# A change to a kernel

A Trainium2 kernel in raw Bass. Each change is traced through the code before it is run; then its result is given, and at the end why.

## The inputs

From the reference program:

~~~python
D_MODEL = 2048
BATCH = 1
SEQ = 256
DEPTH = 2
DEC_BATCH = 8
DEC_SEQ = 8
PAST_LEN = 2048
PAGE_SIZE = 128
N_EVEN = (DEPTH + 1) // 2
N_ODD = DEPTH // 2
ATTN_HEADS = 16
KV_HEADS = 4
HEAD_DIM = 64
GQA_GROUP = ATTN_HEADS // KV_HEADS
ATTN_WIDTH = ATTN_HEADS * HEAD_DIM
KV_WIDTH = KV_HEADS * HEAD_DIM
WINDOW = 128
HGRN_DK = 128
HGRN_DV = 128
HGRN_HEADS = (D_MODEL // 2) // HGRN_DK
HGRN_WIDTH = HGRN_HEADS * HGRN_DK
HGRN_VWIDTH = HGRN_HEADS * HGRN_DV
HGRN_CHUNK = 64
CONV_WIDTH = D_MODEL
CONV_K = 3
EVEN_IN = 2 * ATTN_WIDTH + 2 * KV_WIDTH + 2 * HGRN_WIDTH + 2 * HGRN_VWIDTH
EVEN_MIX = ATTN_WIDTH + HGRN_VWIDTH
ODD_IN = 4 * CONV_WIDTH
RMS_EPS = 1e-6
MASK_VALUE = -1e30
MIN_FORGET = 1e-20
kernel_name = 'hybrid_swa_hgrn2_shortconv_step'
_drawn_inputs = setup_inputs
def setup_inputs(seed: int = 0) -> dict:
    key = jax.random.key(seed)
    k = jax.random.split(key, 21)
    f32 = jnp.float32
    def nrm(kk, shape, scale):
        return jax.random.normal(kk, shape, f32) * scale
    return {
        'x_prompt': nrm(k[0], (BATCH, SEQ, D_MODEL), 1.0),
        'x_sample': nrm(k[1], (DEC_BATCH, DEC_SEQ, D_MODEL), 1.0),
        'cache_k': nrm(k[2], (N_EVEN, DEC_BATCH, WINDOW, KV_HEADS, HEAD_DIM), 1.0),
        'cache_v': nrm(k[3], (N_EVEN, DEC_BATCH, WINDOW, KV_HEADS, HEAD_DIM), 1.0),
        'state_hgrn': nrm(k[4], (N_EVEN, DEC_BATCH, HGRN_HEADS, HGRN_DK, HGRN_DV), 0.5),
        'state_conv': nrm(k[5], (N_ODD, DEC_BATCH, CONV_K - 1, CONV_WIDTH), 1.0),
        'c_prompt': nrm(k[6], (BATCH, D_MODEL), 1.0),
        'c_sample': nrm(k[7], (DEC_BATCH, D_MODEL), 1.0),
        'norm_w': 1.0 + nrm(k[8], (DEPTH, D_MODEL), 0.02),
        'ada_w': nrm(k[9], (DEPTH, D_MODEL, 3 * D_MODEL), 0.5 * D_MODEL ** -0.5),
        'ada_b': nrm(k[10], (DEPTH, 3 * D_MODEL), 0.02),
        'even_w_in': nrm(k[11], (N_EVEN, D_MODEL, EVEN_IN), D_MODEL ** -0.5),
        'even_w_out': nrm(k[12], (N_EVEN, EVEN_MIX, D_MODEL), EVEN_MIX ** -0.5),
        'q_norm_w': 1.0 + nrm(k[13], (N_EVEN, HEAD_DIM), 0.02),
        'k_norm_w': 1.0 + nrm(k[14], (N_EVEN, HEAD_DIM), 0.02),
        'attn_sinks': nrm(k[15], (N_EVEN, ATTN_HEADS), 0.5),
        'hgrn_lb_logits': nrm(k[16], (N_EVEN, HGRN_WIDTH), 0.5),
        'hgrn_norm_w': 1.0 + nrm(k[17], (N_EVEN, HGRN_DV), 0.02),
        'odd_w_in': nrm(k[18], (N_ODD, D_MODEL, ODD_IN), D_MODEL ** -0.5),
        'odd_conv_w': nrm(k[19], (N_ODD, CONV_K, CONV_WIDTH), CONV_K ** -0.5),
        'odd_w_out': nrm(k[20], (N_ODD, CONV_WIDTH, D_MODEL), CONV_WIDTH ** -0.5),
    }
def setup_inputs(seed=0):
    import zlib
    import numpy as np
    out = dict(_drawn_inputs(seed))
    spreads = {}
    factors = {'q_norm_w': 42.924, 'k_norm_w': 8.572, 'attn_sinks': 64.0, 'hgrn_norm_w': 24.144}
    for name, (base, spread) in spreads.items():
        noise = np.random.default_rng([zlib.crc32(name.encode()), seed]).standard_normal(out[name].shape)
        drawn = base * np.exp(spread * noise) if base else spread * noise
        out[name] = __import__('jax').numpy.asarray(drawn.astype(out[name].dtype))
    for name, factor in factors.items():
        out[name] = (out[name] * factor).astype(out[name].dtype)
    return out
~~~

## The kernel

This version passes the check below. Parts that the changes do not touch are left out, as marked.

~~~python
from contextlib import ExitStack
import concourse.bass as bass
from concourse import mybir
F32 = mybir.dt.float32
F32R = mybir.dt.float32r
ALU = mybir.AluOpType
ACT = mybir.ActivationFunctionType
AX = mybir.AxisListType
ds = bass.ds
P = 128
D = 2048
KC = D // P
SEQ, NB, NJ = 256, 8, 8
NS = NB * NJ
T = SEQ + NS
NSEQ = 1 + NB
UC = 256
QK = 4
HEADS, KVH, HD, WIN = 16, 4, 64, 128
HH, DK = 8, 128
# ... lines 21 to 24 left out
U_KV, U_Q, U_QB, U_F, U_I, U_ZA, U_ZB, U_OUT0, U_IN1, U_OUT1 = 0, 2, 6, 10, 14, 18, 22, 26, 34, 66
U_END = 74
C_Q, C_K, C_V, C_QB, C_S, C_KB, C_I, C_Z = 0, 8, 10, 12, 20, 28, 36, 44
C_END = 60
C_X0 = C_Z
C_X1 = 0
# ... lines 31 to 36 stand in the diff
    def __call__(self, ins):
        ins.then_inc(self.sem, 1)
        self.n += 1
        return ins
    def settle(self):
        self.eng.wait_ge(self.sem, self.n if self.reg is None else self.reg * self.per + self.n)
    def enter(self, reg, per):
        self.reg, self.per, self.start = reg, per, self.n
    def leave(self, times):
        assert self.n - self.start == self.per, (self.n - self.start, self.per)
        self.n = self.start + self.per * times
        self.reg = None
def hybrid_step_kernel(nc, a, o):
    ctx = ExitStack()
    def sem(name):
        return ctx.enter_context(nc.semaphore(name))
# ... lines 53 to 62 left out
    raw = sb("raw", [P, 4, QK, UC])
    wh = sb("wh", [P, 4, QK, UC], F32R)
    o_wl = at[0]
    wl = sb("wl", [P, 4, QK, UC], F32R)
    adaw2 = sb("adaw2", [P, 4, QK, UC], F32, o_wl)
    o_adaw = at[0]
    adaw = sb("adaw", [P, 4, QK, UC])
    o_h = at[0]
    hh = sb("hh", [P, KC, T], F32R)
    hl = sb("hl", [P, KC, T], F32R)
    o_acts = at[0]
    acts = sb("acts", [P, C_END, T])
# ... lines 75 to 87 left out
    cond = sb("cond", [P, KC, 32])
    mods = sb("mods", [P, 96, NSEQ])
# ... lines 90 to 102 left out
    adab = vecs[:, 0:96]
# ... lines 104 to 107 left out
    qn, kn, hn = (vecs[:, V2 + 88 + n:V2 + 89 + n] for n in range(3))
# ... lines 109 to 148 left out
    bank = [ctx.enter_context(nc.psum_tensor(f"bank{n}", [P, 512], F32)) for n in range(4)]
    pproj = ctx.enter_context(nc.psum_tensor("pproj", [P, 4, 512], F32))
    s_wq = [sem(f"w_landed{n}") for n in range(4)]
    s_aq = [sem(f"ada_landed{n}") for n in range(4)]
    s_aq2 = [sem(f"ada2_landed{n}") for n in range(4)]
    h_nrm, h_aff = sem("h_normed"), sem("h_affine")
    s_cst, s_vec, s_xin, s_cin, s_scin = (sem(x) for x in ("const_landed", "vec_landed", "x_landed", "c_landed", "sc_landed"))
    hi_ready, lo_ready, quarter_used = (sem(x) for x in ("hi_ready", "lo_ready", "quarter_used"))
    h_sq, xc_new, lb_exp = sem("squared"), sem("x1_written"), sem("lb_exp")
    hp_out = sem("prompt_state_stored")
    bank_free = [sem("bank_free0"), sem("bank_free1")]
    h_hi, h_ready, hb_ready = sem("h_hi"), sem("h_ready"), sem("hb_ready")
    ada_used, ada_out, ada_sel, mod_done = (sem(x) for x in ("ada_used", "ada_out", "ada_sel", "mod_done"))
    pool_s, dve_s, act_s = sem("pool_steps"), sem("dve_steps"), sem("act_steps")
    consts = sem("consts")
    s_tp, s_tpe = sem("start_transposed"), sem("start_evacuated")
    vecs_done = sem("vecs_done")
    csig, cond_done = sem("csig"), sem("cond_done")
# ... lines 167 to 179 left out
    g_sc, g_st, g_u, g_s, g_o, g_osq, g_sum, g_ms, g_y, g_g, g_x = (
# ... lines 181 to 185 left out
    s0_in, hs_out, g_vz = [sem(f"s0_landed{n}") for n in range(3)], sem("state_stored"), sem("hg_vz")
# ... lines 187 to 192 left out
    w_in0, w_out0 = wview(a["even_w_in"][0]), wview(a["even_w_out"][0])
    w_in1, w_out1 = wview(a["odd_w_in"][0]), wview(a["odd_w_out"][0])
# ... lines 195 to 208 stand in the diff
            return
        with eng.Fori(0, n) as i:
            for s, per in steps:
                s.enter(i, per)
            body(i)
        for s, _ in steps:
            s.leave(n)
# ... lines 216 to 232 left out
    def _(sp):
# ... lines 234 to 236 left out
        sp.dma_start(vnat2[0:32, 0, :], a["norm_w"].rearrange("l (c p) -> (l c) p", p=P)).then_inc(s_vec, 16)
        sp.dma_start(vnat2[32:80, 0, :], a["odd_conv_w"].rearrange("l i (c p) -> (l i c) p", p=P)).then_inc(s_vec, 16)
        sp.dma_start(vnat2[80:88, 0, :], a["hgrn_lb_logits"].rearrange("l (c p) -> (l c) p", p=P)).then_inc(s_vec, 16)
        for n, name in ((0, "q_norm_w"), (1, "k_norm_w")):
            for half in range(2):
                sp.dma_start(vnat2[88 + n:89 + n, 0, 64 * half:64 * half + 64], a[name]).then_inc(s_vec, 16)
        sp.dma_start(vnat2[90:91, 0, :], a["hgrn_norm_w"]).then_inc(s_vec, 16)
        sp.dma_start(scnat[:, 0, :], a["state_conv"].rearrange("l b r d -> (l b r) d")).then_inc(s_scin, 16)
        def load_ada(G, col, layer):
# ... lines 246 to 282 stand in the diff
                load_unit(U_IN1 + 4 * i + k, w_in1, part * D + i * UC)
        loop(sp, 8, in1)
# ... lines 285 to 289 left out
    def _(pool):
# ... lines 291 to 341 left out
        pool.dma_start(lmask[64:128], lmask[0:64]).then_inc(s_cst, 16)
        pool.dma_start(sinkp[:, :], a["attn_sinks"][0:1, :].partition_broadcast(P)).then_inc(s_cst, 16)
# ... lines 344 to 350 stand in the diff
        pool.dma_start(vc[:], a["cache_v"][0].rearrange("b s k d -> s b (k d)")).then_inc(cache_in, 16)
        for n, (src, dst) in enumerate((("cache_k", "ck_s"), ("cache_v", "cv_s"))):
            pool.dma_start(o[dst][0, :, 0:WIN - NJ].rearrange("b s k d -> b (s k d)"),
                           a[src][0, :, NJ:WIN].rearrange("b s k d -> b (s k d)")).then_inc(passthru, 16)
        pool.wait_ge(t_sb, 3)
        for n, (src, dp, dst) in enumerate(((knat, "ck_p", "ck_s"), (vnat, "cv_p", "cv_s"))):
# ... lines 357 to 402 left out
        pool.wait_ge(hs_out, 16 * HH)
        pool.wait_ge(hp_out, 16 * HH)
# ... lines 405 to 407 left out
    def _(pe):
        mm, tr = nc.tensor.matmul, nc.tensor.transpose
        def unit(U, par, oph, opl, opset, between=None):
            b0 = 2 * par
# ... lines 412 to 420 stand in the diff
                    between()
                pe.wait_ge(lo_ready, 4 * base + q + 1)
                pe.wait_ge(h_ready, KC * opset + QK * q + QK)
                for m in range(2):
                    for k in range(QK):
                        kk = QK * q + k
                        out = pproj[:, b0 + m, 0:T]
                        cs = slice(m * P, m * P + P)
                        mm(out, wh[:, q, k, cs], oph[:, kk, :], start=(kk == 0), stop=False)
# ... lines 430 to 444 stand in the diff
                pe.wait_ge(mod_done, G)
            for m in range(2):
                last = mm(bank[1][:, NSEQ * m:NSEQ * m + NSEQ], adas[:, m * P:m * P + P], sel[:],
                          start=True, stop=True)
            last.then_inc(ada_sel, 1)
# ... lines 450 to 459 left out
            last = tr(bank[2][:, 16 * c:16 * c + 16], scnat[:, 0, c * P:c * P + P], ident[0:16, 0:16])
# ... lines 461 to 470 stand in the diff
                pe.wait_ge(xc_act, c - 1)
            for t in range(3):
                r = P if t < 2 else NS
# ... lines 474 to 483 stand in the diff
                pe.wait_ge(xc_act, KC)
            else:
                pe.wait_ge(ss_done, KC)
            mm(bank[2][:, 0:T], ones[:], ssq, start=True, stop=True).then_inc(ss_sum, 1)
        pe.wait_ge(consts, 2)
        pe.wait_ge(xc_act, KC)
        mm(bank[3][:, 0:WIN], rep8[:], m8[:, 0, 0:WIN], start=True, stop=True).then_inc(s_tp, 1)
# ... lines 491 to 501 stand in the diff
                pe.wait_ge(n_ms, s)
# ... lines 503 to 530 stand in the diff
            if j >= 3:
                pe.wait_ge(j_max, j - 2)
            ps = sc_ps[j % 3]
            if j < HEADS:
                kv, rows = j // 4, slice(64 * (j % 2), 64 * (j % 2) + 64)
# ... lines 536 to 564 left out
        def outputs(j):
# ... lines 566 to 569 left out
            if j < HEADS:
                kv = j // 4
# ... lines 572 to 596 left out
        for t, ps in enumerate((bank[0], bank[1], pproj[:, 3, :])):
# ... lines 598 to 603 left out
        for j in range(20):
# ... lines 605 to 609 left out
            if j >= 1:
# ... lines 611 to 618 stand in the diff
        def hgrn_scores(h):
# ... lines 620 to 631 left out
            kk, qq = acts[:, C_KB + h, :], acts[:, C_QB + h, :]
# ... lines 633 to 712 left out
        def spread_roots():
            pe.wait_ge(rsel, 1)
            pe.wait_ge(g_nt, 1)
            for h in range(HH):
                if h >= 2:
                    pe.wait_ge(g_y, h - 1)
                g = slice(32 * (h % 4), 32 * (h % 4) + 32)
                mm(bank[h % 2][:, 0:T], blk[g, :], orow[g, T * (h // 4):T * (h // 4) + T], start=True, stop=True)\
# ... lines 721 to 734 stand in the diff
            ada_select(40 + i)
# ... lines 736 to 750 left out
        def out1(i):
            first = isinstance(i, int) and i == 0
# ... lines 753 to 762 left out
    def _(act):
        A = nc.scalar.activation
        st = Steps(act, act_s)
        def split_hi(U, q):
            act.wait_ge(s_wq[q], 16 * U + 16)
            if not isinstance(U, int) or U > 0:
                act.wait_ge(quarter_used, 4 * U + q - 3)
            A(wh[:, q], raw[:, q], ACT.Copy).then_inc(hi_ready, 1)
        def around(U, evac, last=False):
            if not last:
                for q in range(3):
                    split_hi(U + 1, q)
            if evac:
                act.wait_ge(quarter_used, 4 * U + 4)
                act.wait_ge(hi_ready, 4 * U + 7)
# ... lines 778 to 783 stand in the diff
                act.wait_ge(ada_sel, G)
            A(adas[:], bank[0][:, 0:UC], ACT.Copy).then_inc(ada_out, 1)
        act.wait_ge(s_tp, 1)
        A(soft[:, 0:KC * NSEQ], bank[0][:, 0:KC * NSEQ], ACT.Sigmoid).then_inc(csig, 1)
        act.wait_ge(s_tp, 2)
# ... lines 789 to 796 stand in the diff
            if c >= 2:
                act.wait_ge(sqr, c)
# ... lines 799 to 806 stand in the diff
        A(smask[:, WIN:WIN + 512], bank[3][:, 0:512], ACT.Copy).then_inc(s_tpe, 1)
# ... lines 808 to 814 left out
        def modulate(layer, j, par):
            n = KC // 2 * layer + j + 1
            h = hbs[par]
            act.wait_ge(h_nrm, n)
            for e in range(2):
                sh = mods[:, ds(48 * layer + 2 * j + e, 1), 0:1].rearrange("p c s -> p (c s)")
                s1c = s1[:, ds(2 * j + e, 1), 0:1].rearrange("p c s -> p (c s)")
                last = A(h[:, e, 0:SEQ], h[:, e, 0:SEQ], ACT.Identity, bias=sh, scale=s1c)
            last.then_inc(h_aff, 1)
            act.wait_ge(hb_ready, n)
            act.wait_ge(h_aff, n)
            A(hh[:, ds(2 * j, 2), :], h, ACT.Copy).then_inc(h_hi, 1)
        def head_squares(x, s):
            if not (isinstance(s, int) and s == 0):
                act.wait_ge(n_q, s)
            A(soft[:, 0:2 * T].rearrange("p (m t) -> p m t", m=2), x, ACT.Square).then_inc(n_sq, 1)
        def head_rsqrt(s):
            act.wait_ge(n_ms, s + 1)
            act_y = soft[:, 2 * T:4 * T]
            rsqrt(act_y, soft[:, 0:2 * T]).then_inc(n_y, 1)
        nc.scalar.preload_act_table_set("natural_log_exp_and_others")
# ... lines 836 to 868 stand in the diff
                            act.wait_ge(g_f, n + 1)
                            A(acts[:, ds(C_S + 2 * n, 2), :], acts[:, ds(C_S + 2 * n, 2), :], ACT.Ln, scale=16.0)\
                                .then_inc(g_ln, 1)
                        elif name == "f":
                            A(acts[:, ds(C_S + 4 * i + 2 * p, 2), :], ps, ACT.Sigmoid)
# ... lines 874 to 889 stand in the diff
            hbuf, half = hbufs[h % 2], 4 * SEQ
# ... lines 891 to 908 left out
        for t, ps in enumerate((bank[0], bank[1], pproj[:, 3, :])):
# ... lines 910 to 953 left out
        for h in range(HH):
# ... lines 955 to 974 left out
            A(om[g, h // 4, :], pproj[g, 3, 0:T], ACT.Copy).then_inc(g_ms, 1)
# ... lines 976 to 978 left out
        for c in range(HH, KC):
            act.wait_ge(g_y, c - HH + 1)
            A(hh[:, c, :], acts[:, C_Z + c, :], ACT.Copy).then_inc(h_hi, 1)
# ... lines 982 to 992 stand in the diff
        def in1(i):
            ada_evac(40 + i)
            for k in range(4):
                U = U_IN1 + 4 * i + k
# ... lines 997 to 1003 stand in the diff
                        A(sz, ps, ACT.Sigmoid).then_inc(e_z, 1)
                around(U, evac)
                if k == 3:
                    for m in range(2):
                        act.wait_ge(e_y, 2 * i + m + 1)
                        A(yh[:, ds(2 * i + m, 1), :], gc[:, m:m + 1, :], ACT.Copy).then_inc(e_yh, 1)
# ... lines 1010 to 1020 left out
        def out1(i):
            first, last = (isinstance(i, int) and i == n for n in (0, 3))
# ... lines 1023 to 1036 left out
    def _(dve):
        V = nc.vector
        st = Steps(dve, dve_s)
        tt, tsc, stt = V.tensor_tensor, V.tensor_scalar, V.scalar_tensor_tensor
        def split_lo(U, q):
            dve.wait_ge(hi_ready, 4 * U + q + 1)
            tt(wl[:, q], raw[:, q], wh[:, q].bitcast(F32), ALU.subtract).then_inc(lo_ready, 1)
        def around(U, evac, last=False):
# ... lines 1045 to 1047 left out
            if evac:
                dve.wait_ge(quarter_used, 4 * U + 4)
                if not last:
                    dve.wait_ge(lo_ready, 4 * U + 7)
# ... lines 1052 to 1057 stand in the diff
               adab[:, ds(2 * G, 2)][:, :, None].to_broadcast([P, 2, NSEQ]), ALU.add).then_inc(mod_done, 1)
        def seqs(ap):
            return ap.rearrange("p (b j) -> p b j", j=NJ)
        dve.wait_ge(csig, 1)
        dve.wait_ge(consts, 1)
        tt(cond[:, :, 0:NSEQ], bank[0][:, 0:KC * NSEQ].rearrange("p (c s) -> p c s", c=KC),
# ... lines 1064 to 1079 stand in the diff
            st(stt(t, t, -0.5, m, ALU.mult, ALU.mult))
            st.settle()
            return stt(y, t, 1.5, y, ALU.add, ALU.mult)
        def token_norm(layer):
            dve.wait_ge(ss_sum, layer + 1)
            tsc(hb[:, 0, :], bank[2][:, 0:T], 1.0 / D, EPS, ALU.mult, ALU.add).then_inc(ms_ready, 1)
# ... lines 1086 to 1088 left out
        def scales(layer, j, n):
            return st(stt(s1[:, ds(j, n), :], mods[:, ds(48 * layer + 16 + j, n), :], 1.0,
                          nw[:, ds(16 * layer + j, n)][:, :, None].to_broadcast([P, n, NSEQ]), ALU.add, ALU.mult))
        def modulate(layer, j, par, cx):
            n = KC // 2 * layer + j + 1
            h = hbs[par]
            tt(h, acts[:, ds(cx + 2 * j, 2), :], rstd[:, None, :].to_broadcast([P, 2, T]), ALU.mult).then_inc(h_nrm, 1)
            dve.wait_ge(h_nrm, n)
            hs = h[:, :, SEQ:T].rearrange("p c (b j) -> p c b j", j=NJ)
            s1c = s1[:, ds(2 * j, 2), 1:NSEQ][:, :, :, None].to_broadcast([P, 2, NB, NJ])
            sh = mods[:, ds(48 * layer + 2 * j, 2), 1:NSEQ][:, :, :, None].to_broadcast([P, 2, NB, NJ])
            st(tt(hs, hs, s1c, ALU.mult))
            st.settle()
            tt(hs, hs, sh, ALU.add).then_inc(hb_ready, 1)
        def low_part(layer, j, par):
            dve.wait_ge(h_hi, KC // 2 * layer + KC * layer + j + 1)
            tt(hl[:, ds(2 * j, 2), :], hbs[par], hh[:, ds(2 * j, 2), :].bitcast(F32), ALU.subtract).then_inc(h_ready, 2)
# ... lines 1106 to 1109 left out
        st(tt(lb[:, 1, :], lb[:, 1, :], lb[:, 2, :], ALU.mult))
        st.settle()
        st(tt(lb[:, 2, :], lb[:, 1, :], lb[:, 1, :], ALU.subtract))
# ... lines 1113 to 1133 stand in the diff
                last = tsc(soft[:, m * T:m * T + T], bank[2 + m][:, 0:T], 1.0 / HD, EPS, ALU.mult, ALU.add)
            last.then_inc(n_ms, 1)
            dve.wait_ge(n_y, s + 1)
            y = soft[:, 2 * T:4 * T]
            st(newton(y, soft[:, 0:2 * T], norm[:, 2 * T:4 * T]))
            st.settle()
            stt(x, x, w, y.rearrange("p (m t) -> p m t", m=2), ALU.mult, ALU.mult).then_inc(n_q, 1)
        def forget(n):
# ... lines 1142 to 1151 left out
            st.settle()
            for m in range(2):
                last = V.tensor_tensor_scan(s2[:, m, :], rmask[:], lnf[:, m, :], 0.0, ALU.mult, ALU.add)
# ... lines 1155 to 1160 stand in the diff
                    U = U0 + 2 * i + p
                    evac = None
                    if name in ("za", "zb"):
                        def evac():
                            dve.wait_ge(z_sig, U - U_ZA + 1)
                            dve.wait_ge(stored, 16)
                            tt(acts[:, ds(C_Z + 2 * (U0 - U_ZA) + 4 * i + 2 * p, 2), :], pproj[:, 2 * p:2 * p + 2, 0:T],
                               hb, ALU.mult).then_inc(bank_free[p], 1)
                    if name == "i":
                        def evac():
# ... lines 1171 to 1183 stand in the diff
            b, kd = acts[:, C_S + h, :], hbuf[:, O_KD:O_B]
            for n, (base, width, lv) in enumerate(SPANS):
# ... lines 1186 to 1200 left out
        def weighted(h):
# ... lines 1202 to 1204 left out
            kk, qq = acts[:, C_KB + h, :], acts[:, C_QB + h, :]
# ... lines 1206 to 1368 left out
        def out0(i):
            for p in range(2):
                def evac():
                    residual(i, p, 32, xc_new, acts[:, ds(C_X1 + 4 * i + 2 * p, 2), :])
                    dve.wait_ge(h_sq, KC + 2 * i + p + 1)
                    for m in range(2):
# ... lines 1375 to 1381 stand in the diff
            if j >= 2:
                dve.wait_ge(h_ready, 2 * KC + 2 * j - 2)
            modulate(1, j, j % 2, C_X1)
# ... lines 1385 to 1388 left out
        def in1(i):
            for k in range(4):
                U = U_IN1 + 4 * i + k
                ps = pproj[:, 2 * (k % 2):2 * (k % 2) + 2, 0:T]
                def evac():
                    if k == 0:
                        for m in range(2):
# ... lines 1396 to 1408 stand in the diff
                            V.tensor_copy(cl[:, 0:2], cin[:, m, 256:258])
                            V.tensor_copy(cl[:, 2:18].rearrange("p (b r) -> p b r", r=2), cs[:, :, 8:10]).then_inc(e_cs, 1)
# ... lines 1411 to 1419 left out
                    elif k == 2:
                        for m in range(2):
                            tt(gc[:, m, 0:SEQ], ps[:, m, 0:SEQ], cv[:, m, 0:SEQ], ALU.mult)
# ... lines 1423 to 1433 stand in the diff
                if k == 3:
                    for m in range(2):
                        dve.wait_ge(e_yh, 2 * i + m + 1)
                        tt(yl[:, ds(2 * i + m, 1), :], gc[:, m:m + 1, :], yh[:, ds(2 * i + m, 1), :].bitcast(F32),
                           ALU.subtract).then_inc(h_ready, 1)
# ... lines 1439 to 1468 left out
~~~

## The check

Each version is built for the chip and then run in the instruction-level simulator with its race detector on. The run must end, and the outputs must be finite and agree with the reference within bounds. A version can fail by a data race, a semaphore race, a deadlock, NaN or inf, wrong values, a read of memory that it has not written, or a refusal by the build. The simulator fills memory that was never written with NaN and refuses most reads of bytes that still belong to an earlier tile.

## Change 1, to the kernel above

~~~diff
--- before.py
+++ after.py
@@ -31,6 +31,11 @@
 C_Y = 20
 C_IN = 0
 GA = 16
+NA = 8
+NE = 4 * NA
+BOFF = 2 * NA - NA // 2
+ADA_COL = [g // 2 + 8 * (g % 2) for g in range(GA)]
+ADA_AT = [0, 3, 6, 8, 10, 12, 14, 16, 16]
 class Steps:
     def __init__(self, eng, sem):
         self.eng, self.sem, self.n, self.reg, self.per = eng, sem, 0, None, 0
@@ -195,14 +200,16 @@
     w_ada = [wview(a["ada_w"][n]) for n in range(2)]
     B = UC
     phases = [
-        ("kv", U_KV, 1, w_in0, lambda i: 4 * B, 0, None),
-        ("q", U_Q, 2, w_in0, lambda i: 2 * i * B, 0, 16),
-        ("qb", U_QB, 2, w_in0, lambda i: 10 * B + 2 * i * B, 0, 20),
-        ("f", U_F, 2, w_in0, lambda i: 14 * B + 2 * i * B, 0, 24),
-        ("i", U_I, 2, w_in0, lambda i: 18 * B + 2 * i * B, 0, 28),
-        ("za", U_ZA, 2, w_in0, lambda i: 6 * B + 2 * i * B, 0, 32),
-        ("zb", U_ZB, 2, w_in0, lambda i: 22 * B + 2 * i * B, 0, 36),
+        ("qb", U_QB + 2, 1, w_in0, lambda i: 12 * B, 0, 16),
+        ("f", U_F, 2, w_in0, lambda i: 14 * B + 2 * i * B, 0, 18),
+        ("i", U_I, 2, w_in0, lambda i: 18 * B + 2 * i * B, 0, 22),
+        ("za", U_ZA, 2, w_in0, lambda i: 6 * B + 2 * i * B, 0, 26),
+        ("zb", U_ZB, 2, w_in0, lambda i: 22 * B + 2 * i * B, 0, 30),
     ]
+    early = [(C_K, 4 * B, 1.0), (C_V, 5 * B, 1.0)] + [(C_Q + 2 * n, n * B, 1.0) for n in range(4)] + [
+        (C_QB + 2 * n, (10 + n) * B, float(DK) ** -0.5) for n in range(2)]
+    def ada_done(j):
+        return [g for g in range(4) if ADA_AT[j] < 4 * g + 4 <= ADA_AT[j + 1]]
     def loop(eng, n, body, *steps):
         if n == 1:
             body(0)
@@ -246,37 +253,59 @@
             for s in range(4):
                 sp.wait_ge(ada_used, 4 * G - 3 + s)
                 sp.dma_start(adaw[:, s], w_ada[layer][:, QK * s:QK * s + QK, ds(col, UC)]).then_inc(s_aq[s], 16)
-        def load_ada_pair(i):
-            for e, (buf, landed) in enumerate(((adaw, s_aq), (adaw2, s_aq2))):
-                for s in range(4):
-                    if not (isinstance(i, int) and i == 0):
-                        sp.wait_ge(ada_used, 8 * i + 4 * e - 7 + s)
-                    sp.dma_start(buf[:, s], w_ada[0][:, QK * s:QK * s + QK, ds((2 * i + e) * UC, UC)])\
-                        .then_inc(landed[s], 16)
+        def load_ada_chunk(cc):
+            G, s = divmod(cc, 4)
+            if G in (2, 3, 4):
+                sp.wait_ge(ada_used, 4 * (G - 2) + s + 1)
+            elif G > 4:
+                sp.wait_ge(ada_used, 4 * (G - 1) + s + 1)
+            buf, landed = (adaw2, s_aq2) if G in (1, 3) else (adaw, s_aq)
+            sp.dma_start(buf[:, s], w_ada[0][:, QK * s:QK * s + QK, ds(ADA_COL[G] * UC, UC)]).then_inc(landed[s], 16)
+        def load_early(n):
+            u, kq = n % NA, n // NA
+            if n >= 4:
+                sp.wait_ge(lo_ready, n - 3)
+            sp.dma_start(raw[:, n % 4], w_in0[:, QK * kq:QK * kq + QK, ds(early[u][1], UC)]).then_inc(s_wq[n % 4], 16)
         def load_unit(U, w, col, wait=True):
             for q in range(4):
                 if wait:
                     sp.wait_ge(lo_ready, 4 * U + q - 3)
                 sp.dma_start(raw[:, q], w[:, QK * q:QK * q + QK, ds(col, UC)]).then_inc(s_wq[q], 16)
-        load_ada_pair(0)
         for t in range(2):
             sp.dma_start(xnat[:, t, :], a["x_prompt"][0, t * P:(t + 1) * P, :]).then_inc(s_xin, 16)
         sp.dma_start(xnat[0:NS, 2, :], a["x_sample"].rearrange("b j d -> (b j) d")).then_inc(s_xin, 16)
-        with sp.Fori(1, GA // 2) as i:
-            load_ada_pair(i)
+        for cc in range(16):
+            load_ada_chunk(cc)
+        for n in range(3):
+            load_early(n)
+        for n in range(NE):
+            if n < NE - NA:
+                for cc in range(ADA_AT[n % NA], ADA_AT[n % NA + 1]):
+                    load_ada_chunk(16 * (n // NA + 1) + cc)
+            if n + 3 < NE:
+                load_early(n + 3)
         for name, U0, n, w, col, _, G0 in phases:
             def body(i):
                 for p in range(2):
                     U = U0 + 2 * i + p
                     if G0 is not None:
-                        g = G0 if G0 < 24 else G0 - 24
-                        load_ada(G0 + 2 * i + p, (g + 2 * i + p) * UC, G0 // 24)
-                    load_unit(U, w, col(i) + p * UC, name != "kv" or p > 0)
-            loop(sp, n, body)
+                        G = G0 + 2 * i + p
+                        load_ada(G, G % 24 * UC, G // 24)
+                    load_unit(U, w, col(i) + p * UC)
+            for i in range(n):
+                body(i)
         def out0(i):
             for p in range(2):
                 load_unit(U_OUT0 + 2 * i + p, w_out0, (2 * i + p) * UC)
-        loop(sp, 4, out0)
+                if not (isinstance(i, int) and 2 * i + p in (0, 7)):
+                    load_ada(33 + 2 * i + p, (9 + 2 * i + p) * UC, 1)
+        sp.wait_ge(g_o, 6 * HH)
+        sp.wait_ge(hp_out, 16 * HH)
+        sp.wait_ge(hs_out, 16 * HH)
+        out0(0)
+        with sp.Fori(1, 3) as i:
+            out0(i)
+        out0(3)
         def in1(i):
             load_ada(40 + i, (16 + i) * UC, 1)
             for k, part in enumerate((0, 1, 2, 3)):
@@ -344,7 +373,7 @@
         with nc.allow_non_contiguous_dma("128 sink values, once"):
             pool.dma_start(sinks[:, :], a["attn_sinks"][0, :][:, None].to_broadcast([HEADS, NJ])).then_inc(s_cst, 16)
         pool.wait_ge(xc_act, KC)
-        pool.wait_ge(quarter_used, 8)
+        pool.wait_ge(quarter_used, NE)
         pool.dma_start(xspill, acts[:, C_X0:C_X0 + KC, :].rearrange("p c t -> p (c t)")).then_inc(stored, 16)
         pool.wait_ge(quarter_used, 4 * U_OUT0)
         pool.dma_start(ckn[:], a["cache_k"][0].rearrange("b s k d -> s b (k d)")).then_inc(cache_in, 16)
@@ -412,9 +441,9 @@
             first = not isinstance(U, int) or U >= 2
             if first:
                 if isinstance(U, int):
-                    pe.wait_ge(bank_free[par], U // 2)
+                    pe.wait_ge(bank_free[par], BOFF + U // 2)
                 else:
-                    pe.wait_ge(bank_free[par], U[0])
+                    pe.wait_ge(bank_free[par], U[0] + BOFF)
             base = U if isinstance(U, int) else U[1]
             for q in range(4):
                 if q == 2 and between:
@@ -430,15 +459,43 @@
                         mm(out, wh[:, q, k, cs], opl[:, kk, :], start=False, stop=False)
                         last = mm(out, wl[:, q, k, cs], oph[:, kk, :], start=False, stop=(kk == KC - 1))
                 last.then_inc(quarter_used, 1)
-        def ada_accumulate(G, landed, first=False, buf=adaw, sems=s_aq):
-            if not first:
-                pe.wait_ge(ada_out, G)
+        def ada_accumulate(G):
+            pe.wait_ge(ada_out, G)
             for s in range(4):
-                pe.wait_ge(sems[s], landed)
+                pe.wait_ge(s_aq[s], 16 * (G - 1))
                 for j in range(4):
-                    last = mm(bank[0][32 * j:32 * j + 32, 0:UC], cond[:, QK * s + j, :], buf[:, s, j, :],
+                    last = mm(bank[0][32 * j:32 * j + 32, 0:UC], cond[:, QK * s + j, :], adaw[:, s, j, :],
                               start=(s == 0), stop=(s == 3), skip_group_check=True)
                 last.then_inc(ada_used, 1)
+        def ada_chunk(cc):
+            G, s = divmod(cc, 4)
+            if G and s == 0:
+                pe.wait_ge(ada_out, G)
+            buf = adaw2 if G in (1, 3) else adaw
+            pe.wait_ge(s_aq2[s] if G in (1, 3) else s_aq[s], 16 * (1 + G // 2) if G < 4 else 16 * (G - 1))
+            for j in range(4):
+                last = mm(bank[0][32 * j:32 * j + 32, 0:UC], cond[:, QK * s + j, :], buf[:, s, j, :],
+                          start=(s == 0), stop=(s == 3), skip_group_check=True)
+            last.then_inc(ada_used, 1)
+        def ada_first(G):
+            for s in range(4):
+                ada_chunk(4 * G + s)
+        def early_quarter(n):
+            u, kq = n % NA, n // NA
+            if n >= 2:
+                pe.wait_ge(bank_free[n % 2], n // 2)
+            pe.wait_ge(lo_ready, n + 1)
+            for m in range(2):
+                out = pproj[:, 2 * (n % 2) + m, 0:T]
+                cs = slice(m * P, m * P + P)
+                for k in range(QK):
+                    kk = QK * kq + k
+                    if m == 0 and k % 2 == 0:
+                        pe.wait_ge(h_ready, kk + 2)
+                    mm(out, wh[:, n % 4, k, cs], hh[:, kk, :], start=(k == 0), stop=False)
+                    mm(out, wh[:, n % 4, k, cs], hl[:, kk, :], start=False, stop=False)
+                    last = mm(out, wl[:, n % 4, k, cs], hh[:, kk, :], start=False, stop=(k == QK - 1))
+            last.then_inc(quarter_used, 1)
         def ada_select(G, first=False):
             pe.wait_ge(ada_out, G + 1)
             if not first:
@@ -461,10 +518,8 @@
         last.then_inc(s_tp, 1)
         pe.wait_ge(cond_done, 1)
         pe.wait_ge(s_tpe, 3)
-        ada_accumulate(0, 16, True)
-        ada_select(0, True)
-        ada_accumulate(1, 16, buf=adaw2, sems=s_aq2)
-        ada_select(1)
+        pe.wait_ge(cond_done, 1)
+        pe.wait_ge(s_tpe, 3)
         pe.wait_ge(s_xin, 48)
         for c in range(KC):
             if c >= 2:
@@ -474,10 +529,9 @@
                 last = tr(bank[2 + c % 2][:, t * P:t * P + r], xnat[0:r, t, c * P:c * P + P], ident[0:r, 0:r])
             last.then_inc(s_tp, 1)
             if c == KC // 2 - 1:
-                ada_accumulate(2, 32)
-                ada_select(2)
-        ada_accumulate(3, 32, buf=adaw2, sems=s_aq2)
-        ada_select(3)
+                ada_first(0)
+        ada_select(0, True)
+        ada_first(1)
         def norm_sum(layer):
             if layer == 0:
                 pe.wait_ge(sqr, KC + 1)
@@ -491,11 +545,11 @@
         pe.wait_ge(s_tpe, 4)
         mm(bank[3][:, 0:512], rep8[:], m8[:, 0, WIN:WIN + 512], start=True, stop=True).then_inc(s_tp, 1)
         norm_sum(0)
-        with pe.Fori(2, GA // 2) as i:
-            ada_accumulate(2 * i, 16 * i + 16)
-            ada_select(2 * i)
-            ada_accumulate(2 * i + 1, 16 * i + 16, buf=adaw2, sems=s_aq2)
-            ada_select(2 * i + 1)
+        ada_select(1)
+        ada_first(2)
+        ada_select(2)
+        ada_first(3)
+        ada_select(3)
         def head_sums(s):
             pe.wait_ge(n_sq, s + 1)
             if not (isinstance(s, int) and s == 0):
@@ -503,28 +557,34 @@
             for m in range(2):
                 last = mm(bank[2 + m][:, 0:T], blk[:], soft[:, m * T:m * T + T], start=True, stop=True)
             last.then_inc(n_sum, 1)
+        for n in range(NE):
+            if n < NE - NA:
+                sg, jn = n // NA + 1, n % NA
+                for cc in range(ADA_AT[jn], ADA_AT[jn + 1]):
+                    ada_chunk(16 * sg + cc)
+            early_quarter(n)
+            if n < NE - NA:
+                for g in ada_done(n % NA):
+                    ada_select(4 * (n // NA + 1) + g)
+            if n in (26, 28, 30):
+                head_sums((n - 26) // 2)
         for name, U0, n, w, col, opset, G0 in phases:
             def body(i):
                 for p in range(2):
-                    if G0 is not None:
-                        ada_accumulate(G0 + 2 * i + p, 16 * (G0 + 2 * i + p - GA // 2 + 1))
-                    if isinstance(i, int):
-                        unit(U0 + 2 * i + p, p, hh, hl, opset)
-                    else:
-                        unit((i + U0 // 2, i * 2 + U0 + p), p, hh, hl, opset)
-                    if G0 is not None:
-                        ada_select(G0 + 2 * i + p)
+                    U = U0 + 2 * i + p
+                    ada_accumulate(G0 + 2 * i + p)
+                    unit(U, p, hh, hl, opset)
+                    ada_select(G0 + 2 * i + p)
                     if name == "qb":
-                        head_sums(2 * i + p + 1)
-            loop(pe, n, body)
-            if name == "q":
-                head_sums(0)
+                        head_sums(p + 3)
+            for i in range(n):
+                body(i)
         sc_ps = [bank[2], bank[3], pproj[:, 0, :]]
         pt_ps = [bank[0], pproj[:, 2, :]]
         o_ps = [bank[1], pproj[:, 3, :]]
-        pe.wait_ge(bank_free[0], U_OUT0 // 2)
-        pe.wait_ge(bank_free[1], U_OUT0 // 2)
-        pe.wait_ge(mod_done, 40)
+        pe.wait_ge(bank_free[0], BOFF + U_OUT0 // 2)
+        pe.wait_ge(bank_free[1], BOFF + U_OUT0 // 2)
+        pe.wait_ge(mod_done, 34)
         pe.wait_ge(n_q, 5)
         pe.wait_ge(k_sw, 1)
         def scores(j):
@@ -611,8 +671,8 @@
                 outputs(j - 1)
         outputs(19)
         pe.wait_ge(j_g, 20)
-        pe.wait_ge(bank_free[0], U_OUT0 // 2)
-        pe.wait_ge(bank_free[1], U_OUT0 // 2)
+        pe.wait_ge(bank_free[0], BOFF + U_OUT0 // 2)
+        pe.wait_ge(bank_free[1], BOFF + U_OUT0 // 2)
         def square_sum(h):
             pe.wait_ge(g_osq, h + 1)
             mm(pproj[:, 3, 0:T], ones[:], osq[:], start=True, stop=True).then_inc(g_sum, 1)
@@ -721,14 +781,21 @@
                     .then_inc(g_xb, 1)
         def out0(i):
             for p in range(2):
-                first = isinstance(i, int) and p == 0
+                extra = not (isinstance(i, int) and 2 * i + p in (0, 7))
+                first = isinstance(i, int) and 2 * i + p == 0
+                if extra:
+                    pe.wait_ge(g_y, HH)
+                    ada_accumulate(33 + 2 * i + p)
                 unit((i + U_OUT0 // 2, i * 2 + U_OUT0 + p), p, hh, hl, 1, spread_roots if first else None)
+                if extra:
+                    ada_select(33 + 2 * i + p)
         out0(0)
-        with pe.Fori(1, 4) as i:
+        with pe.Fori(1, 3) as i:
             out0(i)
+        out0(3)
         norm_sum(1)
         def in1(i):
-            ada_accumulate(40 + i, 16 * (41 - GA // 2 + i))
+            ada_accumulate(40 + i)
             for k in range(4):
                 U = U_IN1 + 4 * i + k
                 unit((i * 2 + (U_IN1 + k) // 2, U), k % 2, hh, hl, 2)
@@ -778,6 +845,16 @@
                 evac()
             if not last:
                 split_hi(U + 1, 3)
+        def split_early(n):
+            act.wait_ge(s_wq[n % 4], 16 * (n // 4) + 16)
+            if n >= 4:
+                act.wait_ge(quarter_used, n - 3)
+            A(wh[:, n % 4], raw[:, n % 4], ACT.Copy).then_inc(hi_ready, 1)
+        def first_partial(n):
+            act.wait_ge(quarter_used, n + 1)
+            c, _, scale = early[n]
+            A(acts[:, c:c + 2, :], pproj[:, 2 * (n % 2):2 * (n % 2) + 2, 0:T], ACT.Copy, scale=scale)\
+                .then_inc(bank_free[n % 2], 1)
         def ada_evac(G, first=False):
             act.wait_ge(ada_used, 4 * G + 4)
             if not first:
@@ -789,8 +866,6 @@
         A(vecs[:, 0:187], bank[1][:, 0:187], ACT.Copy).then_inc(vecs_done, 1)
         act.wait_ge(s_tp, 3)
         A(sct[:], bank[2][:, 0:256].rearrange("p (c r) -> p c r", c=KC), ACT.Copy).then_inc(s_tpe, 3)
-        ada_evac(0, True)
-        ada_evac(1)
         for c in range(KC):
             act.wait_ge(s_tp, 4 + c)
             ps = bank[2 + c % 2][:, 0:T]
@@ -799,8 +874,8 @@
             A(xsq[:, c % 2, :], ps, ACT.Square).then_inc(h_sq, 1)
             A(acts[:, C_X0 + c, :], ps, ACT.Copy).then_inc(xc_act, 1)
             if c == KC // 2 - 1:
-                ada_evac(2)
-        ada_evac(3)
+                ada_evac(0, True)
+        ada_evac(1)
         act.wait_ge(s_tp, 4 + KC)
         A(smask[:, 0:WIN], bank[3][:, 0:WIN], ACT.Copy).then_inc(s_tpe, 1)
         act.wait_ge(s_tp, 5 + KC)
@@ -836,33 +911,43 @@
         token_rsqrt(0)
         act.wait_ge(lb_exp, 1)
         A(lb[:, 1, :], lb[:, 0, :], ACT.Exp).then_inc(lb_exp, 1)
-        with act.Fori(2, GA // 4) as i:
-            ada_evac(2 * i)
-            ada_evac(2 * i + 1)
-        with act.Fori(GA // 4, GA // 2) as i:
-            for e in range(2):
-                ada_evac(2 * i + e)
-                modulate(0, 2 * i + e - GA // 2, e)
-        for q in range(4):
-            split_hi(0, q)
+        ada_evac(2)
+        modulate(0, 0, 0)
+        ada_evac(3)
+        modulate(0, 1, 1)
+        for n in range(3):
+            split_early(n)
+        for n in range(NE):
+            sg, jn = n // NA + 1, n % NA
+            if 1 <= n <= NA:
+                first_partial(n - 1)
+            if n < NE - NA:
+                for g in ada_done(jn):
+                    ada_evac(4 * sg + g)
+                if jn % 4 == 3:
+                    modulate(0, 2 * sg + jn // 4, jn // 4)
+            split_early(n + 3)
+            if n in (26, 28, 30):
+                x = {26: C_K, 28: C_Q, 30: C_Q + 2}[n]
+                act.wait_ge(bank_free[n // 30], 14 - (n == 26))
+                head_squares(acts[:, x:x + 2, :], (n - 26) // 2)
+            if n in (27, 29, 31):
+                head_rsqrt((n - 27) // 2)
+        split_early(NE + 3)
         for name, U0, n, w, col, opset, G0 in phases:
             def body(i):
                 for p in range(2):
                     U = U0 + 2 * i + p
-                    if G0 is not None:
-                        ada_evac(G0 + 2 * i + p)
+                    ada_evac(G0 + 2 * i + p)
                     if name == "qb":
-                        head_squares(acts[:, ds(C_Q + 4 * i + 2 * p, 2), :], 2 * i + p + 1)
+                        act.wait_ge(bank_free[p], 15)
+                        head_squares(acts[:, C_Q + 4 + 2 * p:C_Q + 6 + 2 * p, :], p + 3)
                     ps = pproj[:, 2 * p:2 * p + 2, 0:T]
                     def store(c, scale=1.0):
                         A(acts[:, ds(c + 4 * i + 2 * p, 2), :], ps, ACT.Copy, scale=scale).then_inc(bank_free[p], 1)
                     def evac():
-                        if name == "kv":
-                            A(acts[:, C_K + 2 * p:C_K + 2 * p + 2, :], ps, ACT.Copy).then_inc(bank_free[p], 1)
-                        elif name == "q":
-                            store(C_Q)
-                        elif name == "qb":
-                            store(C_QB, float(DK) ** -0.5)
+                        if name == "qb":
+                            store(C_QB + 4, float(DK) ** -0.5)
                         elif name == "i":
                             store(C_I)
                             n = 2 * i + p
@@ -874,16 +959,13 @@
                             A(acts[:, ds(C_KB + 4 * i + 2 * p, 2), :], ps, ACT.Sigmoid, scale=-1.0)\
                                 .then_inc(bank_free[p], 1)
                         else:
-                            act.wait_ge(bank_free[1 - p], i + U0 // 2 + p)
+                            act.wait_ge(bank_free[1 - p], BOFF + i + U0 // 2 + p)
                             A(hb, ps, ACT.Sigmoid).then_inc(z_sig, 1)
                         if name == "qb":
-                            head_rsqrt(2 * i + p + 1)
+                            head_rsqrt(p + 3)
                     around(U, evac)
-            loop(act, n, body, *(((st, 2),) if name == "qb" else ()))
-            if name == "kv":
-                head_squares(acts[:, C_K:C_K + 2, :], 0)
-            if name == "q":
-                head_rsqrt(0)
+            for i in range(n):
+                body(i)
         nc.scalar.preload_act_table_set("natural_log_exp_and_others")
         def decays(h):
             act.wait_ge(g_d, 2 * h + 1)
@@ -982,11 +1064,16 @@
         def out0(i):
             for p in range(2):
                 U = U_OUT0 + 2 * i + p
+                if not (isinstance(i, int) and 2 * i + p in (0, 7)):
+                    ada_evac(33 + 2 * i + p)
                 def evac():
                     act.wait_ge(xc_new, 2 * i + p + 1)
                     A(hb, acts[:, ds(C_X1 + 4 * i + 2 * p, 2), :], ACT.Square).then_inc(h_sq, 1)
                 around(U, evac)
-        loop(act, 4, out0)
+        out0(0)
+        with act.Fori(1, 3) as i:
+            out0(i)
+        out0(3)
         token_rsqrt(1)
         for j in range(KC // 2):
             modulate(1, j, j % 2)
@@ -997,7 +1084,7 @@
                 ps = pproj[:, 2 * (k % 2):2 * (k % 2) + 2, 0:T]
                 def evac():
                     if k == 0:
-                        act.wait_ge(bank_free[1], U_IN1 // 2 + 2 * i - 1)
+                        act.wait_ge(bank_free[1], BOFF + U_IN1 // 2 + 2 * i - 1)
                         A(u_sb, ps, ACT.Copy).then_inc(bank_free[0], 1)
                     elif k == 3:
                         act.wait_ge(h_ready, 3 * KC + 2 * i)
@@ -1052,6 +1139,25 @@
                 evac()
             if not last:
                 split_lo(U + 1, 3)
+        def split_early(n):
+            dve.wait_ge(hi_ready, n + 1)
+            if n < 4:
+                dve.wait_ge(ada_used, 16)
+            tt(wl[:, n % 4], raw[:, n % 4], wh[:, n % 4].bitcast(F32), ALU.subtract).then_inc(lo_ready, 1)
+        def add_partial(n):
+            dve.wait_ge(quarter_used, n + 1)
+            c, _, scale = early[n % NA]
+            dst, ps = acts[:, c:c + 2, :], pproj[:, 2 * (n % 2):2 * (n % 2) + 2, 0:T]
+            if scale == 1.0:
+                last = tt(dst, ps, dst, ALU.add)
+            else:
+                last = stt(dst, ps, scale, dst, ALU.mult, ALU.add)
+            last.then_inc(bank_free[n % 2], 1)
+        def mod_first(G):
+            dve.wait_ge(ada_sel, G + 1)
+            c = 2 * ADA_COL[G]
+            tt(mods[:, c:c + 2, :], bank[1][:, 0:2 * NSEQ].rearrange("p (m s) -> p m s", m=2),
+               adab[:, c:c + 2][:, :, None].to_broadcast([P, 2, NSEQ]), ALU.add).then_inc(mod_done, 1)
         def mod_out(G):
             dve.wait_ge(ada_sel, G + 1)
             tt(mods[:, ds(2 * G, 2), :], bank[1][:, 0:2 * NSEQ].rearrange("p (m s) -> p m s", m=2),
@@ -1064,16 +1170,12 @@
            soft[:, 0:KC * NSEQ].rearrange("p (c s) -> p c s", c=KC), ALU.mult).then_inc(cond_done, 1)
         dve.wait_ge(vecs_done, 1)
         tt(lb[:, 0, :], lbl, lbl, ALU.subtract).then_inc(lb_exp, 1)
-        mod_out(0)
-        mod_out(1)
         V.memset(ssq, 0.0).then_inc(sqr, 1)
         for c in range(KC):
             dve.wait_ge(h_sq, c + 1)
             dve.wait_ge(sqr, c + 1)
             tt(ssq, ssq, xsq[:, c % 2, :], ALU.add).then_inc(sqr, 1)
-            if c == KC // 2 - 1:
-                mod_out(2)
-        mod_out(3)
+        mod_first(0)
         def newton(y, m, t):
             st(tt(t, y, y, ALU.mult))
             st.settle()
@@ -1113,21 +1215,18 @@
         st.settle()
         st(tsc(lb[:, 3, :], lb[:, 2, :], -1.0, 1.0, ALU.mult, ALU.add))
         st.settle()
-        with dve.Fori(2, GA // 4) as i:
-            mod_out(2 * i)
-            mod_out(2 * i + 1)
-        with dve.Fori(GA // 4, GA // 2) as i:
-            st.enter(i - GA // 4, 4)
-            for e in range(2):
-                mod_out(2 * i + e)
-                dve.wait_ge(mod_done, 2 * i + e + 1)
-                scales(0, 2 * (2 * i + e - GA // 2), 2)
-                st.settle()
-                modulate(0, 2 * i + e - GA // 2, e, C_X0)
-                low_part(0, 2 * i + e - GA // 2, e)
-        st.leave(GA // 4)
-        for q in range(4):
-            split_lo(0, q)
+        def first_pair(j):
+            dve.wait_ge(mod_done, 2 * j + 2)
+            scales(0, 2 * j, 2)
+            st.settle()
+            modulate(0, j, j % 2, C_X0)
+        mod_first(1)
+        first_pair(0)
+        mod_first(2)
+        low_part(0, 0, 0)
+        mod_first(3)
+        first_pair(1)
+        low_part(0, 1, 1)
         def head_norm(s, x, w):
             dve.wait_ge(n_sum, s + 1)
             for m in range(2):
@@ -1155,6 +1254,25 @@
             st(last)
             st.settle()
         dve.wait_ge(s_cst, 48)
+        for n in range(3):
+            split_early(n)
+        for n in range(NE):
+            sg, jn = n // NA + 1, n % NA
+            if n > NA:
+                add_partial(n - 1)
+            if n < NE - NA:
+                for g in ada_done(jn - 1) if jn else ():
+                    mod_first(4 * sg + g)
+                if jn % 4 == 3:
+                    first_pair(2 * sg + jn // 4)
+            split_early(n + 3)
+            if n < NE - NA and jn % 4 == 3:
+                low_part(0, 2 * sg + jn // 4, jn // 4)
+            if n in (27, 29, 31):
+                x, w = {27: (C_K, kn), 29: (C_Q, qn), 31: (C_Q + 2, qn)}[n]
+                head_norm((n - 27) // 2, acts[:, x:x + 2, :], w)
+        add_partial(NE - 1)
+        split_early(NE + 3)
         for name, U0, n, w, col, opset, G0 in phases:
             def body(i):
                 for p in range(2):
@@ -1171,13 +1289,11 @@
                             forget(2 * i + p)
                     if name == "qb":
                         def evac():
-                            head_norm(2 * i + p + 1, acts[:, ds(C_Q + 4 * i + 2 * p, 2), :], qn)
+                            head_norm(p + 3, acts[:, C_Q + 4 + 2 * p:C_Q + 6 + 2 * p, :], qn)
                     around(U, evac)
-                    if G0 is not None:
-                        mod_out(G0 + 2 * i + p)
-            loop(dve, n, body, *(((st, {"qb": 6, "i": 8}[name]),) if name in ("qb", "i") else ()))
-            if name == "q":
-                head_norm(0, acts[:, C_K:C_K + 2, :], kn)
+                    mod_out(G0 + 2 * i + p)
+            for i in range(n):
+                body(i)
         SPANS = ((0, SEQ, LEVELS), (NL * SEQ, NS, LEVELS[3:]))
         def exponents(h):
             hbuf = hbufs[h % 2]
@@ -1375,7 +1491,14 @@
                         tt(ssq, ssq, hb[:, m, :], ALU.add).then_inc(ss_done, 1)
                         dve.wait_ge(ss_done, 4 * i + 2 * p + m + 1)
                 around(U_OUT0 + 2 * i + p, evac)
-        loop(dve, 4, out0, (st, 4))
+                if not (isinstance(i, int) and 2 * i + p in (0, 7)):
+                    mod_out(33 + 2 * i + p)
+        out0(0)
+        with dve.Fori(1, 3) as i:
+            st.enter(i - 1, 4)
+            out0(i)
+        st.leave(2)
+        out0(3)
         scales(1, 0, KC)
         token_norm(1)
         for j in range(KC // 2):
@@ -1396,13 +1519,13 @@
                             V.tensor_copy(cin[:, m, 258:338].rearrange("p (b c) -> p b c", c=10)[:, :, 0:2],
                                           sct[:, ds(2 * i + m, 1), :].rearrange("p c (b r) -> p (c b) r", r=2))
                     elif k == 1:
-                        dve.wait_ge(bank_free[0], 2 * i + U_IN1 // 2 + 1)
+                        dve.wait_ge(bank_free[0], 2 * i + BOFF + U_IN1 // 2 + 1)
                         tt(cin[:, :, 2:258], ps[:, :, 0:SEQ], u_sb[:, :, 0:SEQ], ALU.mult)
                         for m in range(2):
                             cs = cin[:, m, 258:338].rearrange("p (b c) -> p b c", c=10)
                             last = tt(cs[:, :, 2:10], seqs(ps[:, m, SEQ:T]), seqs(u_sb[:, m, SEQ:T]), ALU.mult)
                         last.then_inc(bank_free[1], 1)
-                        dve.wait_ge(bank_free[1], 2 * i + U_IN1 // 2 + 1)
+                        dve.wait_ge(bank_free[1], 2 * i + BOFF + U_IN1 // 2 + 1)
                         for m in range(2):
                             cs = cin[:, m, 258:338].rearrange("p (b c) -> p b c", c=10)
                             cl = cst[:, m, :]
@@ -1423,11 +1546,11 @@
                             cs = cv[:, m, 256:336].rearrange("p (b c) -> p b c", c=10)
                             last = tt(seqs(gc[:, m, SEQ:T]), seqs(ps[:, m, SEQ:T]), cs[:, :, 2:10], ALU.mult)
                         last.then_inc(bank_free[0], 1)
-                        dve.wait_ge(bank_free[0], 2 * i + U_IN1 // 2 + 2)
+                        dve.wait_ge(bank_free[0], 2 * i + BOFF + U_IN1 // 2 + 2)
                     else:
                         dve.wait_ge(e_z, i + 1)
                         tt(sz, sz, ps, ALU.mult).then_inc(bank_free[1], 1)
-                        dve.wait_ge(bank_free[1], 2 * i + U_IN1 // 2 + 2)
+                        dve.wait_ge(bank_free[1], 2 * i + BOFF + U_IN1 // 2 + 2)
                         for m in range(2):
                             tt(gc[:, m, :], gc[:, m, :], sz[:, m, :], ALU.mult).then_inc(e_y, 1)
                 around(U, evac)
~~~

### Trace

1. Hunks in order.
- Constants: NA=8, NE=32, BOFF=16-4=12, ADA_COL, ADA_AT.
- Phases: kv, q and half of qb become `early`; "qb" starts at U_QB+2=8; G0 is now 16, 18, 22, 26, 30.
- SP: `load_ada_chunk`, `load_early` into raw, s_wq, s_aq, s_aq2; unrolled phases; `out0` gains `load_ada(33+2i+p)` and stands behind waits on g_o, hp_out, hs_out.
- Pool: spill waits `quarter_used, NE`.
- PE: `unit` adds BOFF; `ada_chunk`, `early_quarter`, moved selects and head_sums; mod_done 34; out0 with ada work.
- ACT: `split_early`, `first_partial`, moved evacs, head squares, out0.
- DVE: `split_early`, `add_partial`, `mod_first`, `first_pair`, moved head_norm, out0, BOFF in in1.

2. Do the quarter counts join the unit counts? Line 25 gives U_QB=6, so the first phase unit is 8. `unit` waits `lo_ready, 4 * base + q + 1` = 33 for q=0; the early quarters give 32, and split_early(32) the 33rd. ACT and DVE split n=0..2, then n+3 for n=0..31 (3..34), then 35. Unit 8's four quarters are thus ready, and `around(8)` begins with unit 9. SP's load_unit(8) waits lo_ready 29..32. The counts agree.

3. Does bank_free agree? Each parity gets 16 early increments: four by `first_partial` (n=0..7), twelve by `add_partial` (n=8..31). Unit 8 waits BOFF+4=16. Unit 24 waits 12+12=24, that is 16 plus units 8..22 at parity 0, eight of them. After unit 25 the wait `BOFF + U_OUT0 // 2` = 25 on each parity needs all nine phase units (16+9). So unit 25's evacuation must finish before `scores`.

4. Can `add_partial(8)` read acts[C_K] before ACT wrote it? It waits quarter_used 9; PE's quarter 8 waited `bank_free[0]` at 4, which is ACT's first_partials 0, 2, 4, 6. Quarter 9 needs bank_free[1] at 4. add_partial(16) waits 17, and quarter 16 waited bank_free[0] at 8, which includes add_partial(8). The partial sums are ordered.

5. Does `wl` collide with adaw2, which lies at `o_wl`? adaw2 serves G=1 and 3. `split_early` with n<4 waits `ada_used, 16`, so G=0..3 are consumed before the first write. Later G use adaw alone. That aliasing is covered.

6. Ada slots: chunk G=4 waits 4*(4-2)+s+1 = 9+s, the use of G=2 in adaw. G=5 waits 17+s, the use of G=4. Landing counts in adaw are G=0: 16, G=2: 32, G=4: 48=16*(4-1), G=5: 64. `ada_accumulate(16)` waits 240, after 15 loads (0, 2, 4..16 are 15). These match.

7. The early schedule: ada_done gives g=0 at j=1, 1 at j=2, 2 at j=4, 3 at j=6. DVE runs mod_first a step later, so at jn=3 mod_done is 4*sg+2. `first_pair(2)` wants 6 at sg=1, met. Column check: G=4 and 5 give 2 and 10, the shift and scale of pair 2. Quarter 8 wants h_ready 6 to 8, supplied by pairs 2 and 3 during n=3 and 7. At n=3, DVE needs ada_sel 6, issued by PE after quarter 2; quarter 2 needs only bank_free[0]=1, from ACT at its n=1. No cycle there.

8. Head norms: n=26 reads C_K after bank_free[0]=13, whose 13th increment is n=24 (u=0, kq=3). n=28 waits 14, by n=26. n=30 waits bank_free[1]=14, by n=27. In qb, 15 on each side is n=28 and 29, the units of C_Q+4 and C_Q+6. All name the right increments.

9. Now the SP tail: `sp.wait_ge(g_o, 6 * HH)`, `sp.wait_ge(hp_out, 16 * HH)`, `sp.wait_ge(hs_out, 16 * HH)`, then `out0(0)`. Its first act is `load_unit(U_OUT0 + 2 * i + p, ...)`, unit 26. Formerly `loop(sp, 4, out0)` followed the phases, and unit 26's load waited only on lo_ready. Does anything before the HGRN work need unit 26's weights?

10. ACT in phase zb, i=1, p=1: U=22+2+1=25 and `around(U, evac)` with last False. That runs `for q in range(3): split_hi(U + 1, q)` before the evacuation. split_hi(26, 0) does `act.wait_ge(s_wq[q], 16 * U + 16)` = 432. s_wq[0] has 8 early loads (128) plus units 8..25, 18 loads (288): 416. The missing 16 come from unit 26's load alone, which SP holds behind the three waits.

11. Can those waits be met while ACT stands there? ACT has not run unit 25's `A(hb, ps, ACT.Sigmoid).then_inc(z_sig, 1)`. The DVE evac waits `z_sig, U - U_ZA + 1` = 8, and even earlier its split of unit 26 would want hi_ready 105. So bank_free[1] stays at 24 and PE blocks on 25 ahead of `scores` and of all HGRN outputs. ACT's own HGRN part, `decays(h)`, follows the phase loop in its program. The lines that increment hs_out and hp_out are left out; the names are `state_stored` and `prompt_state_stored`, 16 for each of eight heads, and those states come from HGRN work that PE and ACT cannot begin.

12. Could another path load unit 26? The printed SP section contains the phases up to U=25 and then out0; raw has no other printed writer. Each engine's instruction stream runs in its own order, so SP cannot pass its wait. The ring is SP on HGRN completion, ACT on s_wq, DVE on ACT, PE on bank_free[1].

13. The remaining places: out0's G=34..39 use columns 10..15, matching G-24; SP, PE, ACT and DVE all skip 2i+p of 0 and 7. DVE's Fori(1,3) uses `st.enter(i - 1, 4)` with out0(0) counted straight, and leave(2). PE waits g_y HH before ada_accumulate reuses bank[0]. `mod_done, 34` matches G up to 33. No earlier fault appears in these.

14. Weighing: the early quarter pipeline counts out correctly, its riskiest access (wl over adaw2) being closed by `dve.wait_ge(ada_used, 16)`. The SP waits placed before unit 26's load form a cycle that holds on every schedule, since ACT needs unit 26 split before it evacuates unit 25. The forecast is a hang at the end of phase zb. Left-out lines could matter only if g_o, hp_out and hs_out completed before HGRN, which their names and counts speak against.

Verdict before the run: it deadlocks (chance of passing: 4 in 100).

### Result

The version deadlocked.

~~~text
DeadlockException: Deadlock detected!
simulate(): machine quiescent with 8 timeline(s) still parked — deadlock:
  Core 0: DVE waits for ACT, ACT waits for SP, SP waits for PE, PE waits for DVE.
  The program has branches, so an instruction said to be still to come may never run.
  Core 0: DVE is stuck at I-10579 (TensorTensor, kernel.py:1130): hi_ready (Sem119) is 104 and must be >= 105. ACT I-8906 (Activation, kernel.py:837) would add 1, but comes 1 instruction after I-8905, where ACT is stuck; 63 more instructions would add to it.
  Core 0: ACT is stuck at I-8905 (EventSemaphore, just before kernel.py:837): w_landed0 (Sem100) is 416 and must be >= 432. SP I-596 (DMACopy, kernel.py:273) would add 16, but comes 2 instructions after I-594, where SP is stuck; 11 more instructions would add to it.
  Core 0: SP is stuck at I-594 (EventSemaphore, just before kernel.py:273): hg_out (Sem188) is 0 and must be >= 48. PE I-5621 (Matmult, kernel.py:752) would add 1, but comes 405 instructions after I-5139, where PE is stuck; 47 more instructions would add to it.
  Core 0: PE is stuck at I-5139 (EventSemaphore, just before kernel.py:598): bank_free1 (Sem127) is 24 and must be >= 25. DVE I-10588 (TensorTensor, kernel.py:1285) would add 1, but comes 5 instructions after I-10579, where DVE is stuck; 7 more instructions would add to it.
  Core 0: PL is stuck at I-1206 (DMACopy, kernel.py:386): kv_evacuated (Sem161) is 0 and must be >= 3. ACT I-8924 (Activation, kernel.py:995) would add 1, but comes 13 ins
~~~

## Trying a fix

Steps 9 to 11 found it. ACT wants `w_landed0` 432 with 416 landed; SP, before unit 26's load, wants `hg_out` 48 (`6 * HH`) with 0. The waits must guard the first new `load_ada`, G=34, and leave units 26 and 27 loading on `lo_ready` as before.

~~~diff
--- before.py
+++ after.py
@@ -299,8 +299,9 @@
                 load_unit(U_OUT0 + 2 * i + p, w_out0, (2 * i + p) * UC)
                 if not (isinstance(i, int) and 2 * i + p in (0, 7)):
+                    if isinstance(i, int) and i == 0:
+                        sp.wait_ge(g_o, 6 * HH)
+                        sp.wait_ge(hp_out, 16 * HH)
+                        sp.wait_ge(hs_out, 16 * HH)
                     load_ada(33 + 2 * i + p, (9 + 2 * i + p) * UC, 1)
-        sp.wait_ge(g_o, 6 * HH)
-        sp.wait_ge(hp_out, 16 * HH)
-        sp.wait_ge(hs_out, 16 * HH)
         out0(0)
         with sp.Fori(1, 3) as i:
~~~

Units 26 and 27 load as in the passing kernel, so ACT can evacuate unit 25 and the HGRN work can start. G=34 still waits for all three counts, and PE needs it only after unit 26, so no new ring appears. The risk is what the hang hid: whether these counts cover every HGRN user of the bytes of `adaw` (the placement of those users is left out), and the new ada work in out0. The printed counts there agree. Chance of passing: 80 in 100.

The patched version passed the check.

The pass confirms that the ring is gone. The run was in the simulator, not on a chip. The patch cures the fault: all three waits stay, and all ada work stays in `out0`. That G=34 is the load they must guard is likely, since the placement of the HGRN users of the bytes of `adaw` is left out; no run tried it without them. By the printed code they could also stand between the loads of units 26 and 27; no run tried that.

## Why change 1 failed

Each engine runs its own stream, and a parked wait holds everything that follows it; this comes from the code and the message. So no wait may stand ahead of a load that the awaited work itself needs. Before the change, unit 26's load stood behind `lo_ready` alone, which does not depend on HGRN work. The same semaphore ring would hang a chip (not run).

The trace in hindsight. Steps 9 to 11 decided it, and their counts recur in the message. Step 7 says too much where it writes that quarter 2 needs only `bank_free[0]`: `early_quarter(2)` also waits on `lo_ready` and `h_ready`, and the select after it waits on `ada_out`. The lines that increment `hs_out` and `hp_out` are left out, and step 11 inferred their source from names. The message shows SP stopped already at the first wait, on `g_o`, whose next increment lies 405 instructions beyond PE's stuck point. That settles the doubt left in step 14. The pass of the patched version agrees with step 13, which found no further fault in the ada work of `out0`, as far as the simulator shows.

To carry over. When a wait is inserted before loads in one stream, find where each load behind it is first waited for, here a split one unit ahead of its evacuation, and check that the increments the new wait needs do not depend on anything held behind that point.
